# A change to a kernel

A Trainium2 kernel in raw Bass. Each change is traced through the code before it is run; then its result is given, and at the end why.

## The inputs

From the reference program:

~~~python
D_MODEL = 2048
BATCH = 1
SEQ = 256
DEPTH = 1
NUM_MIXERS = 2
EPS = 1e-6
ATT_HEAD_DIM = 64
ATT_Q_HEADS = D_MODEL // ATT_HEAD_DIM
ATT_KV_HEADS = ATT_Q_HEADS // 8
ATT_GROUP = ATT_Q_HEADS // ATT_KV_HEADS
WINDOW = 128
ATT_BLOCK = WINDOW
ROPE_THETA = 10000.0
QKV_WIDTH = (ATT_Q_HEADS + 2 * ATT_KV_HEADS) * ATT_HEAD_DIM
SSM_D_INNER = 2 * D_MODEL
SSM_HEAD_DIM = 64
SSM_HEADS = SSM_D_INNER // SSM_HEAD_DIM
SSM_GROUPS = 8
SSM_HEADS_PER_GROUP = SSM_HEADS // SSM_GROUPS
SSM_STATE = 128
SSM_CONV = 4
SSM_CHUNK = 256
SSM_CONV_DIM = SSM_D_INNER + 2 * SSM_GROUPS * SSM_STATE
SSM_IN_WIDTH = SSM_D_INNER + SSM_CONV_DIM + SSM_HEADS
SSM_NORM_GROUP = SSM_D_INNER // SSM_GROUPS
D_FF = -(-(8 * D_MODEL) // (3 * 256)) * 256
N_ATTN_LAYERS = (DEPTH + NUM_MIXERS - 1) // NUM_MIXERS
N_SSM_LAYERS = DEPTH // NUM_MIXERS
DEPTH_2 = 2
CHUNK = 64
N_A_LAYERS = DEPTH_2 // 2
N_B_LAYERS = DEPTH_2 - N_A_LAYERS
A_INNER = 2 * D_MODEL
A_HEADS = 8
A_DV = A_INNER // A_HEADS
def setup_inputs(seed=0):
    out = dict(first_inputs(seed))
    for name, value in second_inputs(seed + 1).items():
        if name != "x":
            out[name + "_2"] = value
    return out
def setup_inputs(seed=0):
    import zlib
    import numpy as np
    out = dict(_drawn_inputs(seed))
    spreads = {}
    factors = {'mixer_norm': 8.0,
     'ffn_norm': 5.032,
     'attn_q_norm': 8.0,
     'attn_k_norm': 8.0,
     'attn_sinks': 21.608,
     'g_post_2': 23.848,
     'a_conv_b_2': 64.0,
     'a_g_head_2': 31.608,
     'kv_ada_b_2': 17.595,
     'kv_g_2': 37.927,
     'ada_b_2': 6.431,
     'g_pre_2': 5.75,
     'a_conv_w_2': 3.17,
     'b_rel_2': 4.819}
    for name, (base, spread) in spreads.items():
        noise = np.random.default_rng([zlib.crc32(name.encode()), seed]).standard_normal(out[name].shape)
        drawn = base * np.exp(spread * noise) if base else spread * noise
        out[name] = jnp.asarray(drawn.astype(out[name].dtype))
    for name, factor in factors.items():
        out[name] = (out[name] * factor).astype(out[name].dtype)
    return out
~~~

## The kernel

This version passes the check below. Parts that the changes do not touch are left out, as marked.

~~~python
from contextlib import ExitStack
import numpy as np
import concourse.bass as bass
from concourse import mybir
F32 = mybir.dt.float32
F32R = mybir.dt.float32r
BF16 = mybir.dt.bfloat16
I32 = mybir.dt.int32
ALU = mybir.AluOpType
ACT = mybir.ActivationFunctionType
AX = mybir.AxisListType
D = 2048
# ... lines 13 to 25 left out
NROW = 208
# ... lines 27 to 29 left out
YT_ATT, YT_FFN, YT_MIX, YT_KV, YT_BAND = 0, (12, 20, 28), (34, 42), 50, 58
PAIRS = [(0, 0, 4), (1, 0, 2), (1, 2, 2)]
# ... lines 32 to 39 left out
    def wait_ge(self, sem, value):
        if value > self.met.get(id(sem), 0):
            self.met[id(sem)] = value
            self.engine.wait_ge(sem, value)
# ... lines 44 to 55 left out
def ticks(n):
    for _ in range(n):
        yield
# ... lines 59 to 120 left out
class Plan:
    def __init__(self, stream):
        self.stream = stream
        self.slot = {}
# ... lines 125 to 129 left out
        for i, (kind, what, _) in enumerate(stream):
            n[kind] += 1
            self.count[i] = n[kind]
            if kind == "G" or (kind == "A" and what[2] == 7):
# ... lines 134 to 136 left out
                self.slot[i] = slots
                slots += 1
        self.slots = slots
        self.lower = []
        self.batch = []
        p = gs = 0
        for g in range(slots):
            lo = p
            while p < len(stream) and (gs <= g + (LOOK if g >= 8 else 0) or p not in self.slot):
                gs += p in self.slot
# ... lines 147 to 149 left out
        for g in range(slots):
            lo = p
            while p < len(stream) and (gs <= g + (LOOK if g >= 64 else LOOK - 1 if g >= 8 else 0) or p not in self.slot):
                gs += p in self.slot
                p += 1
            self.lower.append(range(lo, p))
def score(plan):
    at = {"g": 0, "chunk": 0, "rows": 0}
    def half(g, name, k, j, par, first, last, need, ts, end):
        return ("half", g, j, name, 2 * k + j, par, first and j == 0, last and j == 1, need, ts, end if j else None)
    def unit(name, k, par, first, last, need):
# ... lines 161 to 164 left out
        yield ("slot", g)
        for j in range(2):
            yield half(g, name, k, j, par, first, last, need(2 * k + j, 1), (0, 1), "unit")
            if j == 1:
                at["g"] += 1
            yield ("tick",)
# ... lines 171 to 177 stand in the diff
                if j == 0:
                    yield from mid.get(n, ())
            yield ("tick",)
            yield from after.get(n, ())
        at["g"] += 4 * t
# ... lines 183 to 186 left out
    def banks(ver):
        return lambda kt, t: ver + (POS[4 * t + kt // 4] if kt < 8 else kt // 2 + 1)
    def done(kt, t):
        return 0
    def chunk(name, need=done, nk=8, after={}, k0=0):
        par = at["chunk"] % 2
        at["chunk"] += 1
        for k in range(k0, nk):
            yield from unit(name, k, par, k == 0, k == nk - 1, need)
            yield from after.get(k, ())
    def outproj(name, need, nk, out, cut=(), tail=2, after=({}, {}), split=None):
        pars = [at["chunk"] % 2, (at["chunk"] + 1) % 2]
        at["chunk"] += 2
        n0 = nk - tail
        edges = (0,) + cut + (n0,)
        for a, b in zip(edges, edges[1:]):
            for c in (0, 1):
                for k in range(a, b):
                    yield from unit(name, k, pars[c], k == 0, False, need)
        for c in (0, 1):
            for k in range(n0, nk):
                yield from unit(name, k, pars[c], False, k == nk - 1, need)
            yield ("out", out, c, pars[c], at["g"], (0, 1))
        for c in (2, 3):
            par = at["chunk"] % 2
            if c == 3 and split:
                at["chunk"] += 1
# ... lines 214 to 219 stand in the diff
                                 lambda: ("out", out, c, par, at["g"], (1,)))
            else:
                yield from chunk(name, need, nk, after[c - 2])
                yield ("out", out, c, par, at["g"], (0, 1))
    def norm_2(second_rows, second_out):
        g = at["g"]
        yield ("mean_x", 2, 0)
        yield ("upper", g + 1)
        yield ("upper", g + 2)
        yield ("scaled", 2, 0)
        yield ("scaled", 2, 1)
        yield from second_rows(mid={2: [("turned", 2, 0)]}, after={2: [("turned", 2, 1)]})
        yield ("shifted", 2, 0)
        yield ("upper_T", 2, 0)
        yield ("lower", g + 1)
        yield ("lower_T", 2, 0)
        yield ("shifted", 2, 1)
        yield ("upper_T", 2, 1)
        yield ("upper", g + 3)
        yield ("lower", g + 2)
        yield second_out()
# ... lines 241 to 252 stand in the diff
        yield ("mean_x", 3, 0)
# ... lines 254 to 298 stand in the diff
        yield ("gated", 1, 0, par)
        for c in range(4):
            yield ("post", 1, 0, c)
        yield from second_rows()
        yield second_out()
        yield ("mean_y", 1, 1)
        yield ("gated", 1, 1, par)
        for c in range(4):
            yield ("post", 1, 1, c)
    def last():
        return (at["chunk"] - 1) % 2, at["g"]
    yield ("turn", 0, 0, 0)
    after = {k: [("turn", 0, k + 1, 0)] for k in range(7)}
    after[2].append(("start", "rotary"))
    after[7] = [("square_in", 0)]
    yield from chunk("X", pairs(0), after=after)
    yield ("start", "kv") + last()
    for g in range(4):
        yield from chunk("X", after={1: [("square_in", 1)], 3: [("square_in", 2)], 4: [("square_in", 3)],
# ... lines 318 to 322 left out
    yield from outproj("Y", steps(YT_ATT), 8, "wo", cut=(4, 6), tail=1,
                       after=({1: turn[0:1], 3: turn[1:2], 5: turn[2:3], 7: turn[3:4]},
                              {2: turn[4:5], 5: turn[5:6]}))
    after = {1: [("stats", 1)] + turn[6:7], 2: turn[7:8]}
    need = pairs(8)
    for gi, (f0, n) in enumerate(FFN_GROUPS):
# ... lines 329 to 331 left out
        for f in range(n):
            yield from chunk("X", need, after=after)
            need, after = done, {}
            ends = [last()]
            yield ("start", "ffn", f0 + f, f, YT_FFN[gi], ends, free)
            yield from chunk("X")
            ends.append(last())
        yield from outproj("Y", pairs(YT_FFN[gi]), 2 * n, "down%d" % gi, split=norm_2 if gi == 2 else None)
    free = at["g"]
    for h in range(8):
# ... lines 342 to 348 stand in the diff
            if c == 0:
                yield ("start", "mix", h, ends, free)
        if h % 4 == 3:
            yield from outproj("Y", pairs(YT_MIX[h // 4]), 8, "aout%d" % (h // 4), split=norm_3 if h == 7 else None)
            free = at["g"]
# ... lines 354 to 360 stand in the diff
        yield from chunk("Y")
        yield ("start", "values", j) + last()
    free = at["g"]
    yield ("band_begin", at["g"])
    for j in range(4):
        yield from chunk("X", pairs(24) if j == 0 else done)
        for _ in range(4 if j else 0):
            yield ("tick",)
        yield ("start", "band", j, free) + last()
        yield from chunk("X")
        yield ("start", "gate_z", j) + last()
    yield from outproj("Y", pairs(YT_BAND), 8, "bout", split=last_rows)
def attention_steps(qready, at):
    begun = []
    k = 0
    while len(begun) < 12 or k <= begun[-1] + STEP_END:
        P = len(begun)
        if P < 12 and (not begun or k >= begun[-1] + (5 if P < 10 else 4)) and (P // 3, PAIRS[P % 3][0]) in qready:
            begun.append(k)
        for P, k0 in enumerate(begun):
            if k - k0 in at:
                at[k - k0](P)
# ... lines 383 to 395 left out
    pv(3)
STAT = {k: i + 1 for i, k in enumerate([0, 1, (2, 0), (2, 1), ("y0", 0), (3, 0), ("y0", 1), (3, 1), ("y1", 0), ("y1", 1)])}
SQUARES = {(2, 0): 19, (2, 1): 20, ("y0", 0): 27, (3, 0): 30, ("y0", 1): 31, (3, 1): 35, ("y1", 0): 42, ("y1", 1): 43}
ORDER = (0, 1, 4, 5, 2, 6, 3, 7)
# ... lines 400 to 406 stand in the diff
N_CONST = 10
TWO_PI = 2.0 * np.pi
MAGIC = 1.5 * 2.0 ** 23
def turn_parts():
    parts, rest = [], TWO_PI
    for bits in (5, 13, 21):
        q = float(np.floor(rest * 2.0 ** bits) / 2.0 ** bits)
        parts.append(q)
        rest -= q
    return parts + [float(np.float32(rest))]
TURN = turn_parts()
def build(nc, A, out):
    ctx = ExitStack()
    with ctx:
# ... lines 421 to 427 left out
        XTH = sb("XTH", [128, 16, 256], F32R)
        XTL = sb("XTL", [128, 16, 256], F32R)
        YTH = sb("YTH", [128, 16, 256], F32R)
        YTL = sb("YTL", [128, 16, 256], F32R)
        X = sb("X", [128, 2, 2048])
        YA = sb("YA", [128, 2, 2048])
        GG = sb("GG", [128, 2048])
# ... lines 435 to 449 left out
        PS = [ctx.enter_context(nc.psum_tensor(f"PS{i}", [128, 512], F32)) for i in range(8)]
        Gb = [[PS[0], PS[1]], [PS[2], PS[3]]]
# ... lines 452 to 457 left out
        s_cols, s_rows, s_pos, s_wg, s_z, s_out = (sem(f"s_{n}") for n in ("cols", "rows", "pos", "wg", "z", "out"))
# ... lines 459 to 461 left out
        s_const, s_rm, s_rst, s_v = (sem(f"s_{n}") for n in ("const", "rm", "rst", "v"))
        s_xh, s_xt, s_yh, s_yt = (sem(f"s_{n}") for n in ("xh", "xt", "yh", "yt"))
        s_ats, s_atv, s_raw, s_a2, s_rows_t = (sem(f"s_{n}") for n in ("ats", "atv", "raw", "a2", "rows_t"))
# ... lines 465 to 469 left out
        s_add, s_sq, s_sg, s_mid, s_ya, s_post = (sem(f"s_{n}") for n in ("add", "sq", "sg", "mid", "ya", "post"))
# ... lines 471 to 490 left out
        rows = ar(8368, NROW)
        posi = AR[:, 4418:4420].bitcast(I32)
        SCR = [acc.rearrange("p a k -> p (a k)"), ZG.rearrange("p a k -> p (a k)")]
        XN = ar(0, 4, 2, 512)
# ... lines 495 to 504 left out
        QS = ar(3072, 2, 512)
# ... lines 506 to 515 left out
        def weights_of(P):
            _, (t, _, n) = P // 3, PAIRS[P % 3]
# ... lines 518 to 544 left out
        Ut = YA[:, 0, 0:128]
        GS = YA[0:16, 0, 128:384]
        KT = YA[:, :, :].rearrange("p a (h k) -> p (a h) k", k=256)
# ... lines 548 to 558 left out
        def pieces(n, i, b, xs_):
            s, m = (POS[i] - 1) % 4, 512 // KTS[i]
            sc, sh = (COLS[VSC0], COLS[VSH0]) if n == 2 else (COLS[VSCK], COLS[VSHK])
            k0 = 4 * (i % 4) if i < 8 else 2 * (i - 8)
            return [(b[:, m * (x - xs_[0]):m * (x - xs_[0]) + m], AT[:, s, m * x:m * x + m],
                     mods[:, sc, k0 + x:k0 + x + 1], mods[:, sh, k0 + x:k0 + x + 1]) for x in xs_]
# ... lines 565 to 571 left out
        def tensor_program(e):
            w = Waits(e)
            tasks = Tasks()
            gfree = [[None, None], [None, None]]
            filled = [0] * 4
            freed = [None] * 4
# ... lines 578 to 585 stand in the diff
                filled[i] += counted
                TB[key] = (i, filled[i])
                return Tb[i], s_tf[i]
            def give(key, sem, value):
                i = TB[key][0]
                busy[i] = False
                turn_no[0] += 1
                since[i] = turn_no[0]
                freed[i] = (sem, value)
# ... lines 595 to 599 left out
            def turn_x(n, k):
                if n == 0:
                    return
                b, full = take(("norm", n, k))
                w.wait_ge(s_const, N_CONST)
                w.wait_ge(s_add, 2 * (k // 2) + 2)
                four_turns(b, lambda j, t: X[:, t, 256 * k + 128 * j:256 * k + 128 * j + 128], full)
                give(("norm", n, k), s_xt, 8 * n + k + 1)
            def turned(n, i):
                t, c = (i // 4, i % 4) if i < 8 else (1, (i - 8) // 2)
                w.wait_ge(s_xn, 8 * (n - 2) + NTH[4 * t + c])
                for key, xs_ in banks_of(n, i):
                    b, full = take(key)
                    for m, x in enumerate(xs_):
                        if i < 8:
                            o = e.transpose(b[:, 128 * m:128 * m + 128], XN[:, c, t, 128 * x:128 * x + 128], ident[:])
                            continue
                        f = 256 * (i % 2) + 128 * x
                        for r in range(2):
                            o = e.transpose(b[:, 256 * m + 128 * r:256 * m + 128 * r + 128], XN[:, c, r, f:f + 128],
                                            ident[:])
                    o.then_inc(full, 1)
                for key, _ in banks_of(n, i):
                    if n == 2:
                        give(key, s_xh, 16 + POS[i])
                    else:
                        give(key, s_raw, POS[i])
            def kv(par, g):
                gfree[par] = [(s_v1, 1), (s_v1, 2)]
                yield from ticks(16)
                for t in range(2):
                    b, full = take(("kd", t))
# ... lines 632 to 638 left out
            def attn_q(g, par, _):
                gfree[par] = [(s_qr, 2 * g + 1), (s_qr, 2 * g + 2)]
                yield from ticks(4)
                for t in range(2):
                    b, full = take(("q", g, t))
# ... lines 644 to 651 left out
            def attn_all():
                def score_(P):
                    g, (t, j0, n) = P // 3, PAIRS[P % 3]
                    k = 128 * (1 + t)
                    banks = [take(("s", P, a)) for a in range(2)]
# ... lines 657 to 666 left out
                def turn(P):
                    t, _, n = PAIRS[P % 3]
# ... lines 669 to 678 left out
                def pv(P):
                    g, (t, j0, n) = P // 3, PAIRS[P % 3]
                    b, _ = take(("o", P), False)
# ... lines 682 to 691 left out
            def ffn(f, slot, ver, ends, free):
# ... lines 693 to 699 left out
                for half in range(2):
                    b, full = take(("mid", f, half))
                    w.wait_ge(s_mid, 2 * f + 2)
                    four_turns(b, lambda j, t: MID[:, t, 128 * (2 * half + j):128 * (2 * half + j) + 128], full)
                    give(("mid", f, half), s_yt, ver + 2 * slot + half + 1)
                    yield
            def gates(_):
                b, full = take("gate")
# ... lines 708 to 722 left out
                b, full = take("gate_t")
# ... lines 724 to 730 left out
                b, full = take("gate_sum")
# ... lines 732 to 738 left out
                yield
                b, full = take("gate_c")
                w.wait_ge(s_gate, 6)
                for t in range(2):
# ... lines 743 to 749 stand in the diff
                    i = e.transpose(b[:, 8 * t:8 * t + 8], MM[:, 128 * t:128 * t + 128], ident[0:8, 0:8])
                i.then_inc(full, 1)
                give("gate_m", s_gate, 9)
                yield
            def mix(h, ends, free):
# ... lines 755 to 758 left out
                for half in range(2):
                    b, full = take(("qkT", h, half))
# ... lines 761 to 766 left out
                b, full = take(("decay", h))
# ... lines 768 to 775 left out
                b, full = take(("qk", h))
# ... lines 777 to 785 left out
                b, full = take(("den", h))
# ... lines 787 to 794 left out
                b, full = take(("num", h, 0))
                e.matmul(b[:, :], PM[:, 0:128], VV[:, 0], start=True, stop=True).then_inc(full, 1)
                yield
                b, full = take(("num", h, 1))
# ... lines 799 to 808 left out
                for half in range(2):
                    b, full = take(("mixT", h, half))
# ... lines 811 to 814 left out
            def to_T(key, n):
                yield from ticks(4)
                for half in range(2):
# ... lines 818 to 821 left out
                    give((key, n, half), s_kq, 2 * n + half + 1)
                    yield
            def keys(j, par, _):
                gfree[par] = [(s_qc0, j + 1), (s_qc1, j + 1)]
                yield from to_T("kT", j)
            def values(j, par, _):
# ... lines 828 to 832 left out
            def gate_z(j, par, _):
# ... lines 834 to 836 left out
            def band(j, free, par, _):
                gfree[par] = [(s_qc0, 4 + j + 1), (s_qc1, 4 + j + 1)]
                yield from to_T("qT", 4 + j)
                def score_(hh):
                    h, n = 4 * j + hh, 4 * j + hh
                    b, full = take(("bs", n))
# ... lines 843 to 846 left out
                def turn(hh):
                    n = 4 * j + hh
                    b, full = take(("bp", n))
# ... lines 850 to 854 left out
                def pv(hh):
                    n = 4 * j + hh
                    b, full = take(("bo", n))
# ... lines 858 to 868 left out
                for half in range(2):
                    b, full = take(("bT", j, half))
# ... lines 871 to 875 left out
            def out(what, c, par, _, ts):
                for t in ts:
                    if what in ("aout0", "aout1", "bout"):
                        n = ("aout0", "aout1", "bout").index(what)
                        gfree[par][t] = (s_ya, 8 * n + 2 * c + t + 1)
                    else:
                        added[0] += 1
                        gfree[par][t] = (s_add, added[0])
# ... lines 884 to 890 stand in the diff
                             ones[:].unsqueeze(1).to_broadcast([128, 4, 128]), start=True, stop=True)
                give(("warm", n_warm[0]), s_const, 2)
            def fold(g):
                v, c = plan.folds[g]
                b, _ = take(("fold", v, c), False)
                w.wait_ge(s_hi, g + 1)
                w.wait_ge(s_lo, g + 1)
                w.wait_ge(s_const, N_CONST)
# ... lines 899 to 904 left out
            kinds = {"kv": kv, "attn_q": attn_q, "attn_all": attn_all, "ffn": ffn, "gates": gates, "mix": mix,
                     "keys": keys, "values": values, "band": band, "gate_z": gate_z}
            warm(18)
            for what, *a in score(plan):
# ... lines 909 to 913 left out
                elif what in ("slot", "ready"):
# ... lines 915 to 917 left out
                elif what == "half":
                    g, j, name, kt, par, first, last, need, ts, end = a
                    TH, TL = (XTH, XTL) if name == "X" else (YTH, YTL)
# ... lines 921 to 924 left out
                    if need:
                        w.wait_ge(s_xt if name == "X" else s_yt, need)
                    for t in ts:
                        p, x, y = Gb[par][t][:, :], TH[:, kt, 128 * t:128 * t + 128], TL[:, kt, 128 * t:128 * t + 128]
# ... lines 929 to 935 left out
                elif what == "turned":
                    turned(*a)
                elif what == "warm":
                    warm(*a)
# ... lines 940 to 943 left out
        def scalar_program(e):
            w = Waits(e)
            tasks = Tasks()
            def full(key):
                i, n = TB[key]
                w.wait_ge(s_tf[i], n)
                return Tb[i]
            def filled(key):
# ... lines 952 to 979 left out
            def shifted(n, i):
                if not BY_ACT[n, i]:
                    return
                key, xs_ = banks_of(n, i)[0]
                b = full(key)
                w.wait_ge(s_sum, 2 if n == 2 else 4)
                if POS[i] > 4:
                    w.wait_ge(*((s_xt, 16 + POS[i] - 4) if n == 2 else (s_yt, YT_KV + POS[i] - 4)))
# ... lines 988 to 990 left out
            def raw(i):
                w.wait_ge(s_sum, 6)
                if i < 8:
                    t, c = i // 4, i % 4
                    dst = RAW[c][:, :, 128 * t:128 * t + 128]
                else:
                    dst = RAW[(i - 8) // 2][:, 2 * (i % 2):2 * (i % 2) + 2]
                m = 512 // KTS[i]
                for key, xs_ in banks_of(3, i):
                    b = full(key)
                    o = e.activation(dst[:, xs_[0]:xs_[-1] + 1],
                                     b[:, 0:m * len(xs_)].rearrange("p (a k) -> p a k", k=m), ACT.Copy)
                o.then_inc(s_raw, 1)
            def upper_T(n, i):
# ... lines 1005 to 1008 left out
                Y, done = (XTH, s_xh) if n == 2 else (YTH, s_yh)
                e.activation(operand(Y, i), shifted_of(i), ACT.Copy).then_inc(done, 1)
# ... lines 1011 to 1031 left out
            def kv(par, g):
                w.wait_ge(s_unit, g)
                for t in range(2):
                    e.activation(SQ2[:, 256 * t:256 * t + 256], Gb[par][t][:, 0:256], ACT.Square).then_inc(s_hsq, 1)
# ... lines 1036 to 1043 left out
            def attn_q(g, par, unit):
# ... lines 1045 to 1047 left out
                head_squares(Gb[par][1][:, :], 2 + 2 * g + 1)
# ... lines 1049 to 1084 left out
            def ffn(f, slot, ver, ends, free):
# ... lines 1086 to 1089 left out
                for t in range(2):
                    e.activation(SGT[:, t], Gb[ends[0][0]][t][:, :], ACT.Silu, scale=rst[:, t:t + 1]).then_inc(s_sg, 1)
                yield from ticks(21)
                for half in range(2):
                    s = 4 * slot + 2 * half
                    w.wait_ge(s_unit, free)
                    halves_T(("mid", f, half), (s, s + 1), None, None)
# ... lines 1097 to 1101 left out
            def gates(_):
                yield from ticks(11)
                b = full("gate")
                e.activation(GS, b[0:16, 0:256], ACT.Copy).then_inc(s_gact, 1)
                yield from ticks(2)
                w.wait_ge(s_gate, 3)
# ... lines 1108 to 1114 stand in the diff
            def mix(h, ends, free):
                at = lambda k, hh=h: NMV * hh + MV[k]
                w.wait_ge(s_unit, ends[0][1])
                if h:
                    w.wait_ge(*filled(("qkT", h - 1, 1)))
                e.activation(QK[:, 0], Gb[ends[0][0]][0][:, :], ACT.Copy).then_inc(s_mixa, 1)
# ... lines 1121 to 1135 left out
                e.activation(VV[:, 0], Gb[ends[1][0]][0][:, :], ACT.Copy).then_inc(s_mixa, 1)
# ... lines 1137 to 1148 left out
                for t in range(2):
                    e.activation(G1[:, t], Gb[ends[2][0]][t][:, :], ACT.Sigmoid).then_inc(s_mixa, 1)
                yield from ticks(16)
                w.wait_ge(s_unit, ends[3][1])
                e.activation(SG[:, 0:512], Gb[ends[3][0]][0][:, :], ACT.Sigmoid)
                e.activation(SG[:, 512:1024], Gb[ends[3][0]][1][:, :], ACT.Sigmoid).then_inc(s_mixa, 1)
# ... lines 1155 to 1161 left out
            def to_T(key, n, dst):
# ... lines 1163 to 1165 left out
                for half in range(2):
                    b = full((key, n, half))
# ... lines 1168 to 1174 left out
            def qc(n, par, g):
# ... lines 1176 to 1178 left out
                e.activation(QC[:, 0], Gb[par][0][:, :], ACT.Copy).then_inc(s_qc0, 1)
# ... lines 1180 to 1182 left out
            def values(j, par, g):
                w.wait_ge(s_unit, g)
                e.activation(V2[:, 0, 512 * j:512 * j + 512], Gb[par][0][:, :], ACT.Copy).then_inc(s_v20, 1)
                yield
            zdone = {}
            def gate_z(j, par, g):
# ... lines 1189 to 1192 left out
                for t in range(2):
                    e.activation(ZG[:, t], Gb[par][t][:, :], ACT.Silu).then_inc(s_z2, 1)
# ... lines 1195 to 1224 left out
            def out(what, c, par, g, ts):
                for t in ts:
# ... lines 1227 to 1229 left out
                    elif what in ("aout1", "bout"):
                        n = ("aout0", "aout1", "bout").index(what)
                        w.wait_ge(s_ya, 8 * n + 2 * c + t + 1)
# ... lines 1233 to 1238 left out
            def batch(g):
                for i in plan.batch[g]:
                    kind, what, _ = stream[i]
# ... lines 1242 to 1258 left out
            w.wait_ge(s_const, 5)
# ... lines 1260 to 1288 left out
        def vector_program(e):
# ... lines 1290 to 1298 left out
            def step(i):
                n_v[0] += 1
                i.then_inc(s_v, 1)
            def settle():
                w.wait_ge(s_v, n_v[0])
# ... lines 1304 to 1341 left out
            def scaled(n, i):
# ... lines 1343 to 1347 left out
            def shifted(n, i):
                if (n, i) not in AT_DVE:
                    return
                key, xs_ = banks_of(n, i)[-1]
                b = full(key)
                w.wait_ge(s_sum, 2 if n == 2 else 4)
                if POS[i] > 4:
                    w.wait_ge(*((s_xt, 16 + POS[i] - 4) if n == 2 else (s_yt, YT_KV + POS[i] - 4)))
# ... lines 1356 to 1358 left out
            def lower_T(n, i):
# ... lines 1360 to 1445 left out
            def kv(par, g):
# ... lines 1447 to 1462 left out
                for t in range(2):
                    turned = QS[:, t, 0:256]
# ... lines 1465 to 1475 left out
            def attn_q(g, par, unit):
                w.wait_ge(s_unit, unit)
                def turned(t):
# ... lines 1479 to 1485 left out
                    rope(Gb[par][t][:, :], 8, CGq, SGq, t, QS[:, t], number + 1).then_inc(s_q, 1)
# ... lines 1487 to 1499 left out
            def attn_all():
                def score_(P):
# ... lines 1502 to 1504 left out
                    w.wait_ge(s_const, N_CONST)
# ... lines 1506 to 1519 left out
                def scale(P):
# ... lines 1521 to 1523 left out
                    step(e.reciprocal(pair(u, 11, j0, n), pair(u, 7, j0, n)))
                    settle()
# ... lines 1526 to 1528 left out
                def pv(P):
                    g, (t, j0, n) = P // 3, PAIRS[P % 3]
                    b = Tb[TB["o", P][0]]
                    h, l = (Y[:, 4 * g + j0:4 * g + j0 + n, 128 * t:128 * t + 128] for Y in (YTH, YTL))
# ... lines 1533 to 1537 left out
            def ffn(f, slot, ver, ends, free):
                yield from ticks(16)
                par, g = ends[1]
                for t in range(2):
                    w.wait_ge(s_sg, 2 * f + t + 1)
                    w.wait_ge(s_unit, g)
                    if f:
                        w.wait_ge(*filled(("mid", f - 1, 1)))
                    e.scalar_tensor_tensor(out=MID[:, t], in0=Gb[par][t][:, :], scalar=rst[:, t:t + 1],
                                           in1=SGT[:, t], op0=ALU.mult, op1=ALU.mult).then_inc(s_mid, 1)
                yield from ticks(5)
                for half in range(2):
                    s = 4 * slot + 2 * half
                    lows_Y(("mid", f, half), (s, s + 1), None)
# ... lines 1552 to 1556 left out
            def gates(_):
# ... lines 1558 to 1560 left out
                e.tensor_tensor(gat, b[:, 0:32].rearrange("p (t c) -> p t c", t=2),
                                rows[:, RG:RG + 16].unsqueeze(1).to_broadcast([128, 2, 16]),
# ... lines 1563 to 1571 left out
                e.tensor_copy(gB, b[:, 0:16].rearrange("p (t c) -> p t c", t=2)).then_inc(s_gate, 1)
                w.wait_ge(s_gate, 5)
                e.tensor_tensor(gc, gat[:, :, 0:8], gB, ALU.subtract).then_inc(s_gate, 1)
                yield from ticks(2)
                b = full("gate_c")
# ... lines 1577 to 1583 stand in the diff
            def mix(h, ends, free):
                at = lambda k, hh=h: NMV * hh + MV[k]
                ata = lambda k: NMA * h + MA[k]
                par, g = ends[0]
                w.wait_ge(s_unit, g)
                if h:
                    w.wait_ge(*filled(("qkT", h - 1, 1)))
                e.tensor_copy(QK[:, 1], Gb[par][1][:, :]).then_inc(s_mix, 1)
                def conv(half, j):
# ... lines 1593 to 1596 left out
                    step(e.tensor_scalar(o, u, wt[3], cols[:, CCB + wcol:CCB + wcol + 1], ALU.mult, ALU.add))
                    for s in (1, 2, 3):
                        settle()
                        i = e.scalar_tensor_tensor(out=o[:, s:256], in0=u[:, 0:256 - s], scalar=wt[3 - s],
                                                   in1=o[:, s:256], op0=ALU.mult, op1=ALU.add)
                        if s < 3 or j == 0:
                            step(i)
# ... lines 1604 to 1629 left out
                e.tensor_copy(VV[:, 1], Gb[par][1][:, :]).then_inc(s_mix, 1)
# ... lines 1631 to 1634 left out
                step(e.tensor_tensor(d1, b[:, 0:2], thr[:, :, h], ALU.max))
                settle()
# ... lines 1637 to 1639 left out
                step(e.reciprocal(rr1, d1))
                yield from ticks(3)
                settle()
                w.wait_ge(s_mixa, ata("sn1"))
                step(e.tensor_tensor(q1, rr1, rr1, ALU.mult))
# ... lines 1645 to 1659 left out
                for t in range(2):
                    s = SG[:, 512 * t:512 * t + 512]
                    e.tensor_tensor(s, s, Gb[par][t][:, :], ALU.mult).then_inc(s_mix, 1)
# ... lines 1663 to 1674 left out
            def qc(n, par, g):
# ... lines 1676 to 1678 left out
                e.tensor_copy(QC[:, 1], Gb[par][1][:, :]).then_inc(s_qc1, 1)
# ... lines 1680 to 1682 left out
            def values(j, par, g):
                yield
                w.wait_ge(s_unit, g)
                e.tensor_copy(V2[:, 1, 512 * j:512 * j + 512], Gb[par][1][:, :]).then_inc(s_v21, 1)
# ... lines 1687 to 1691 left out
            def band(j, free, par, g):
# ... lines 1693 to 1695 left out
                def score_(hh):
# ... lines 1697 to 1708 left out
                    for c in (64, 320):
                        step(e.memset(s[0:64, c:c + 64], NEG))
                    settle()
                    for t in range(2):
                        i = e.tensor_reduce(sm2[:, n, t:t + 1], s[:, 128 * t:128 * t + 128 * (1 + t)], AX.X, ALU.max,
# ... lines 1714 to 1716 left out
                    step(e.reciprocal(sm2[:, n, 4:6], sm2[:, n, 2:4]))
# ... lines 1718 to 1736 left out
            def out(what, c, par, g, ts):
                w.wait_ge(s_rows_t if ts == (0,) else s_unit, g)
                for t in ts:
                    y, x = (Q[:, t, 512 * c:512 * c + 512] for Q in (YA, X))
                    p = Gb[par][t][:, :]
                    if what == "aout1":
                        e.tensor_tensor(y, y, p, ALU.add).then_inc(s_ya, 1)
                    elif what == "bout" and c == 3:
                        continue
                    elif what in ("aout0", "bout"):
                        e.tensor_copy(y, p).then_inc(s_ya, 1)
# ... lines 1748 to 1750 left out
                    return
                n_sq, n_row = (20, 0) if what == "aout1" else (35, 4)
                for t in range(2):
                    y = YA[:, t, 512 * c:512 * c + 512]
# ... lines 1755 to 1768 stand in the diff
                    w.wait_ge(s_post, 4)
                    step(e.tensor_tensor_reduce(XN[:, 3, 1], x, x, 1.0, 0.0, ALU.mult, ALU.add, ssx[:, 3:4]))
            def vector(v, m, h, n, s):
                dst = mods[:, COLS[v], m:m + 1]
# ... lines 1773 to 1796 left out
            freed = {}
            def batch(g):
                for i in plan.lower[g]:
                    kind, what, _ = stream[i]
                    s, n = i % NW, plan.count[i]
                    if kind == "G":
                        low(plan.slot[i], W[:, s])
# ... lines 1804 to 1807 left out
                    elif kind == "A":
# ... lines 1809 to 1812 left out
                        if k == 0:
                            if b in freed:
                                w.wait_ge(*freed[b])
                            step(e.tensor_scalar(a, W[:, s, 0], SC[:, 0:1], None, ALU.mult))
                        else:
                            w.wait_ge(s_ada, n - 1)
                            step(e.scalar_tensor_tensor(out=a, in0=W[:, s, 0], scalar=SC[:, 2 * k:2 * k + 1], in1=a,
                                                        op0=ALU.mult, op1=ALU.add))
                        settle()
                        e.scalar_tensor_tensor(out=a, in0=W[:, s, 1], scalar=SC[:, 2 * k + 1:2 * k + 2], in1=a,
                                               op0=ALU.mult, op1=ALU.add).then_inc(s_ada, 1)
                        if k == 7:
                            w.wait_ge(s_ada, n)
                            low(plan.slot[i], a)
                            freed[b] = (s_lo, plan.slot[i] + 1)
# ... lines 1828 to 1877 left out
        def gpsimd_program(e):
            w = Waits(e)
            for t, v in ((ident[:], 0.0), (onesf, 1.0), (mrow[:], 0.0), (mcT[:], 0.0),
                         (nhalf[:], -0.5)):
                e.memset(t, v).then_inc(s_const, 1)
            w.wait_ge(s_const, 5)
# ... lines 1884 to 1886 left out
            select(ident[:], ALU.not_equal, 1.0, [[-1, 128]], 1).then_inc(s_const, 1)
            select(mrow[:, 0:128], ALU.is_gt, NEG, [[1, 128]], -1).then_inc(s_const, 1)
            select(mrow[:, 128:256], ALU.is_ge, NEG, [[-1, 128]], 1).then_inc(s_const, 1)
            select(mcT[:], ALU.is_ge, NEG, [[1, 128]], -1).then_inc(s_const, 1)
            w.wait_ge(s_const, 9)
            e.tensor_copy(idb[:], ident[:]).then_inc(s_const, 1)
            w.wait_ge(s_const, N_CONST)
# ... lines 1894 to 1941 left out
        def sync_program(e):
            w = Waits(e)
            xd = A["x"][0].rearrange("(t p) d -> p t d", p=128)
            for i, (kind, what, src) in enumerate(stream):
                if i == 0:
                    e.dma_start(cols[:, 0:32], A["cols"][:, 0:32]).then_inc(s_gain, 16)
                if 10 <= i < 18:
                    q = i - 10
                    cs = slice(256 * q, 256 * q + 256)
                    e.dma_start(X[:, :, cs], xd[:, :, cs]).then_inc(s_rx[q], 16)
                if i >= NW:
                    k = i - NW
                    if stream[k][0] == "G":
                        w.wait_ge(s_lo, plan.slot[k] + 1)
# ... lines 1956 to 1964 left out
                if i == 4:
                    e.dma_start(rows, A["rows"].to_broadcast([128, NROW])).then_inc(s_rows, 16)
# ... lines 1967 to 1969 left out
            for t in range(2):
                for c in range(4):
                    w.wait_ge(s_post, 8 + 4 * t + c + 1)
                    cs = slice(512 * c, 512 * c + 512)
                    e.dma_start(od[:, t, cs], X[:, t, cs]).then_inc(s_out, 16)
# ... lines 1975 to 1977 left out
        def _(e):
            tensor_program(e)
        @block.sync
        def _(e):
            sync_program(e)
        @block.scalar
        def _(e):
            scalar_program(e)
        @block.vector
        def _(e):
            vector_program(e)
        @block.gpsimd
        def _(e):
# ... lines 1991 to 1997 left out
def kernel(**inputs):
    import concourse.bacc as bacc
    from concourse.bass_utils import run_bass_kernel_spmd as run
    I = {k: np.asarray(v) for k, v in inputs.items()}
# ... lines 2002 to 2011 left out
    rows = np.concatenate([I["attn_q_norm"][0], I["attn_k_norm"][0], invf, I["attn_sinks"][0], I["a_gate_b_2"][0]])
# ... lines 2013 to 2041 left out
~~~

## The check

Each version is built for the chip and then run in the instruction-level simulator with its race detector on. The run must end, and the outputs must be finite and agree with the reference within bounds. A version can fail by a data race, a semaphore race, a deadlock, NaN or inf, wrong values, a read of memory that it has not written, or a refusal by the build. The simulator fills memory that was never written with NaN and refuses most reads of bytes that still belong to an earlier tile.

## Change 1, to the kernel above

~~~diff
--- before.py
+++ after.py
@@ -171,7 +171,7 @@
     def rows(name, ks, par, nk, need, t, after={}, mid={}):
         for n, k in enumerate(ks):
             g = at["g"] + n
-            yield ("slot" if t == 0 and n == 0 else "ready", g)
+            yield ("ready", g)
             end = "unit" if t else "rows" if k == nk - 1 else None
             for j in range(2):
                 yield half(g, name, k, j, par, k == 0, k == nk - 1, need(2 * k + j, t), (t,), end)
@@ -214,6 +214,8 @@
                 for k in range(nk - 4):
                     yield from unit(name, k, par, k == 0, False, need)
                 at["rows"] += 1
+                yield ("upper", at["g"])
+                yield ("lower", at["g"])
                 yield from rows(name, range(nk - 4, nk), par, nk, need, 0)
                 yield ("out", out, c, par, at["rows"], (0,))
                 yield from split(lambda **at_: rows(name, range(nk - 4, nk), par, nk, need, 1, **at_),
@@ -241,12 +243,12 @@
         yield ("lower_T", 2, 1)
         yield ("lower", g + 3)
         yield ("mean_x", 2, 1)
-        yield from first_rows("X", 2, banks(16))
+        yield from first_rows()
     def norm_3(second_rows, second_out):
         g = at["g"]
+        yield ("gated", 0, 0, None)
         yield ("mean_y", 0, 0)
         yield ("upper", g + 1)
-        yield ("gated", 0, 0, None)
         for c in range(4):
             yield ("post", 0, 0, c)
         yield from second_rows()
@@ -254,45 +256,81 @@
         yield ("upper", g + 2)
         yield second_out()
         yield ("scaled", 3, 0)
-        yield ("warm", 12)
+        yield ("warm", 10)
         yield ("turned", 3, 0)
+        yield ("warm", 4)
         yield ("lower", g + 1)
-        yield ("mean_y", 0, 1)
-        yield ("gated", 0, 1, None)
         yield ("shifted", 3, 0)
         yield ("upper_T", 3, 0)
+        yield ("upper", g + 3)
+        yield ("mean_y", 0, 1)
         yield ("scaled", 3, 1)
         yield ("turned", 3, 1)
+        yield ("warm", 2)
         yield ("lower_T", 3, 0)
-        yield ("upper", g + 3)
-        yield ("lower", g + 2)
-        yield ("post", 0, 1, 0)
         yield ("shifted", 3, 1)
         yield ("upper_T", 3, 1)
-        yield ("post", 0, 1, 1)
+        yield ("lower", g + 2)
+        yield ("gated", 0, 1, None)
+        for c in range(4):
+            yield ("post", 0, 1, c)
         yield ("lower_T", 3, 1)
         yield ("lower", g + 3)
-        yield ("post", 0, 1, 2)
-        yield ("post", 0, 1, 3)
         yield ("mean_x", 3, 1)
-        yield from first_rows("Y", 3, banks(YT_KV))
-    def first_rows(name, n, need):
+        need = banks(YT_KV)
         g = at["g"]
         par = at["chunk"] % 2
-        raw = lambda *o: [("raw", i) for i in o] if n == 3 else []
+        yield ("upper", g)
+        yield from raw(0)
+        yield ("scaled", 3, 4)
+        yield ("lower", g)
+        yield ("scaled", 3, 5)
+        yield from rows("Y", range(4), par, 8, need, 0, after={1: [("warm", 8)], 2: [("turned", 3, 4)],
+                                                             3: [("turned", 3, 5)]})
+        yield from shift(3, 4)
+        yield from raw(1)
+        yield ("scaled", 3, 2)
+        yield ("scaled", 3, 6)
+        yield from shift(3, 5)
+        yield from raw(4)
+        yield from rows("Y", range(4), par, 8, need, 1, after={0: [("turned", 3, 12)], 3: [("turned", 3, 13)]})
+        yield from shift(3, 12)
+        yield ("upper", g + 1)
+        yield ("lower", g + 1)
+        yield ("upper", g + 2)
+        yield ("scaled", 3, 3)
+        yield ("scaled", 3, 7)
+        yield ("lower", g + 2)
+        yield from shift(3, 13)
+        yield from raw(5)
+        yield ("upper", g + 3)
+        yield ("lower", g + 3)
+    def raw(i):
+        yield ("raw", i)
+    def shift(n, i):
+        yield ("shifted", n, i)
+        yield ("upper_T", n, i)
+        yield ("lower_T", n, i)
+    def first_rows():
+        n, need = 2, banks(16)
+        g = at["g"]
+        par = at["chunk"] % 2
         fill = [[("upper", g + x), ("lower", g + x)] for x in range(4)]
-        begin = [("start", "gates", g)] if n == 2 else []
-        yield from rows(name, range(4), par, 8, need, 0, mid={3: [("turned", n, 4)]}, after={
+        yield from fill[0]
+        yield from rows("X", range(4), par, 8, need, 0, mid={3: [("turned", n, 4)]}, after={
             0: [("scaled", n, 4), ("scaled", n, 5)],
-            3: [("turned", n, 5), ("shifted", n, 4), ("upper_T", n, 4), ("scaled", n, 2), ("lower_T", n, 4)]
-            + raw(0, 1) + [("shifted", n, 5), ("upper_T", n, 5), ("scaled", n, 6), ("lower_T", n, 5)] + begin})
-        yield from rows(name, range(4), par, 8, need, 1, after={
-            0: fill[1] + raw(4, 5) + [("scaled", n, 3), ("scaled", n, 7), ("turned", n, 12)],
-            1: fill[2] + later(n, 12), 2: fill[3] + [("turned", n, 13)], 3: later(n, 13) + [("turned", n, 14)]})
-    def later(n, i):
-        return [("shifted", n, i), ("upper_T", n, i), ("lower_T", n, i)] + ([("raw", i)] if n == 3 else [])
-    def rest(name, n, need):
-        return chunk(name, need, k0=4, after={4: later(n, 14) + [("turned", n, 15)], 5: later(n, 15)})
+            3: [("turned", n, 5), ("shifted", n, 4), ("upper_T", n, 4), ("scaled", n, 2), ("lower_T", n, 4),
+                ("shifted", n, 5), ("upper_T", n, 5), ("scaled", n, 6), ("lower_T", n, 5), ("start", "gates", g)]})
+        yield from rows("X", range(4), par, 8, need, 1, after={
+            0: fill[1] + [("scaled", n, 3), ("scaled", n, 7), ("turned", n, 12)],
+            1: fill[2] + list(shift(n, 12)), 2: fill[3] + [("turned", n, 13)],
+            3: list(shift(n, 13)) + [("turned", n, 14)]})
+    def rest(n):
+        if n == 2:
+            return chunk("X", banks(16), k0=4, after={4: list(shift(2, 14)) + [("turned", 2, 15)], 5: shift(2, 15)})
+        return chunk("Y", banks(YT_KV), k0=4, after={
+            4: [("turned", 3, 14), ("raw", 12)] + list(shift(3, 14)), 5: [("turned", 3, 15), ("raw", 13)]
+            + list(shift(3, 15)), 6: [("raw", 14), ("raw", 15)]})
     def last_rows(second_rows, second_out):
         par = last()[0]
         yield ("mean_y", 1, 0)
@@ -342,7 +380,7 @@
         ends = []
         for c in range(4):
             if h == 0 and c == 0:
-                yield from rest("X", 2, banks(16))
+                yield from rest(2)
             else:
                 yield from chunk("X")
             ends.append(last())
@@ -354,7 +392,7 @@
     yield ("start", "second")
     for j in range(4):
         if j == 0:
-            yield from rest("Y", 3, banks(YT_KV))
+            yield from rest(3)
         else:
             yield from chunk("Y")
         yield ("start", "keys", j) + last()
@@ -400,7 +438,7 @@
 NTH = {i: n + 1 for n, i in enumerate(ORDER)}
 POS = {i: n + 1 for n, i in enumerate((0, 1, 4, 5, 12, 13, 14, 15))}
 BY_ACT = {(2, 0): 2, (2, 1): 4, (2, 4): 2, (2, 5): 4, (2, 12): 2, (2, 13): 2, (2, 14): 2, (2, 15): 2,
-          (3, 0): 4, (3, 1): 4, (3, 4): 2, (3, 5): 4, (3, 12): 2, (3, 13): 0, (3, 14): 2, (3, 15): 0}
+          (3, 0): 2, (3, 1): 4, (3, 4): 2, (3, 5): 4, (3, 12): 2, (3, 13): 2, (3, 14): 2, (3, 15): 2}
 KTS = {i: 4 if i < 8 else 2 for i in POS}
 AT_ACT = {x: n + 1 for n, x in enumerate(x for x in BY_ACT if BY_ACT[x])}
 AT_DVE = {x: n + 1 for n, x in enumerate(x for x in BY_ACT if BY_ACT[x] < KTS[x[1]])}
@@ -578,8 +616,8 @@
             busy = [False] * 4
             since = [0] * 4
             turn_no = [0]
-            def take(key, counted=True):
-                i = min((k for k in range(4) if not busy[k]), key=lambda k: since[k])
+            def take(key, counted=True, of=()):
+                i = min(of or (k for k in range(4) if not busy[k]), key=lambda k: since[k])
                 busy[i] = True
                 if freed[i]:
                     w.wait_ge(*freed[i])
@@ -743,7 +781,7 @@
                     i = e.transpose(b[0:8, 128 * t:128 * t + 128], gc[:, t], ident[:])
                 i.then_inc(full, 1)
                 give("gate_c", s_gate, 7)
-                yield from ticks(2)
+                yield from ticks(4)
                 b, full = take("gate_m")
                 w.wait_ge(s_gate, 8)
                 for t in range(2):
@@ -884,7 +922,7 @@
             n_warm = [0]
             def warm(n):
                 n_warm[0] += 1
-                b, _ = take(("warm", n_warm[0]), False)
+                b, _ = take(("warm", n_warm[0]), False, [k for k in range(4) if freed[k] == (s_const, 2)])
                 w.wait_ge(s_const, 2)
                 for _ in range(n):
                     e.matmul(b[:, :].rearrange("p (a k) -> p a k", k=128), ones[:],
@@ -1108,7 +1146,7 @@
                 e.activation(gt2, gt, ACT.Exp).then_inc(s_gact, 1)
                 w.wait_ge(s_gact, 3)
                 e.activation(gt, gt2, ACT.Ln, bias=onesf[:, 0:1]).then_inc(s_gact, 1)
-                yield from ticks(7)
+                yield from ticks(9)
                 w.wait_ge(s_gate, 9)
                 e.activation(thr, gt2, ACT.Exp, scale=-1.0).then_inc(s_gact, 1)
                 yield
@@ -1577,7 +1615,7 @@
                 e.tensor_copy(SG[0:8, 0:256], b[0:8, 0:256]).then_inc(s_gate, 1)
                 w.wait_ge(s_gate, 7)
                 e.tensor_tensor_scan(MM, SG[0:8, 0:256], SG[0:8, 0:256], 0.0, ALU.max, ALU.max).then_inc(s_gate, 1)
-                yield from ticks(2)
+                yield from ticks(4)
                 b = full("gate_m")
                 e.tensor_tensor(gt2, gB, b[:, 0:16].rearrange("p (t c) -> p t c", t=2), ALU.add).then_inc(s_gate, 1)
                 yield
@@ -1755,14 +1793,17 @@
                     w.wait_ge(s_sq, n_sq + 2 * c + t + 1)
                     w.wait_ge(s_row, n_row + c + 1)
                     step(e.tensor_tensor(y, y, GG[:, 512 * c:512 * c + 512], ALU.mult))
+            ZL = [XN[:, 3, 0], XN[:, 2, 1]]
             def gated(p, t, par):
-                y = YA[:, t, 1536:2048]
                 w.wait_ge(s_row, 4 * p + 4)
-                step(e.tensor_tensor(y, Gb[par][t][:, :] if p else y, GG[:, 1536:2048], ALU.mult))
+                if p == 0:
+                    w.wait_ge(s_ya, 15 + t)
+                settle()
+                step(e.tensor_tensor(ZL[t], Gb[par][t][:, :] if p else YA[:, t, 1536:2048], GG[:, 1536:2048], ALU.mult))
             def post(p, t, c):
                 w.wait_ge(s_rst, STAT["y%d" % p, t])
                 settle()
-                y, x = YA[:, t, 512 * c:512 * c + 512], X[:, t, 512 * c:512 * c + 512]
+                y, x = ZL[t] if c == 3 else YA[:, t, 512 * c:512 * c + 512], X[:, t, 512 * c:512 * c + 512]
                 e.scalar_tensor_tensor(out=x, in0=y, scalar=rst[:, t:t + 1], in1=x, op0=ALU.mult,
                                        op1=ALU.add).then_inc(s_post, 1)
                 if (p, t, c) == (0, 0, 3):
~~~

### Trace

1. The diff, in order.
- `rows`: "slot" becomes "ready" for every unit.
- `outproj` split: explicit `upper`/`lower` of g before the t=0 rows.
- `norm_2` calls `first_rows()`.
- `norm_3`: `gated` moves earlier, warms are split, the t=1 posts are grouped, the first rows are written inline.
- `raw`, `shift`, `first_rows`, `rest` are rewritten; their callers follow.
- `BY_ACT`: (3,0) 4→2, (3,13) 0→2, (3,15) 0→2.
- `take` gains `of`; `warm` passes the banks whose `freed` is `(s_const, 2)`.
- `gates`: two more ticks on PE, ACT and DVE.
- `gated`/`post`: the c=3 product goes to `ZL[t]`, in XN, instead of YA.

2. Does every t=0 row group still get its batch? `outproj` yields `upper`, `lower` at `at["g"]` before `rows(..., 0)`. `first_rows` yields `fill[0]`, and `norm_3` yields `upper g`, `lower g`. `at["g"] += 4 * t` leaves g unchanged by t=0, so the numbers agree. In `norm_2`, `norm_3` and `first_rows` the `upper` and `lower` of g+1 to g+3 each occur once. In norm_3's inline rows they now come after both row groups, whereas g+1 formerly came after t=1, k=0. The t=0 rows already needed units g to g+3 before batch g+1, so lookahead must supply them. The t=1 rows reuse the same four units and need nothing new. The handlers for "slot" are left out.

3. Can the earlier `upper g+3` in norm_3 block ACT on a DMA that waits for DVE? DVE has passed `lower g+1` by then. With equal lookahead the upper side leads by two slots, or three where LOOK-1 applies. A weight load waits for item i-NW. NW is left out, but a ring near three entries would contradict the lookahead depth. PE's `second_rows` precede this point, so the units they release do not depend on it.

4. Scaled and transposed order in norm 3. DVE runs scaled 0, 1, 4, 5, 2, 6, 3, 7, which is exactly `ORDER`. `turned` runs 0, 1, 4, 5, 12, 13, 14, 15. For 12 it waits for 8 + `NTH[6]` = 14 and for 14 for 8 + `NTH[7]` = 16. Each scaled piece is yielded before the transposes that need it.

5. Raw order and release. Raws run 0, 1, 4, 5, 12, 13, 14, 15, so `s_raw` counts 1..8 in step with `POS`. Releasing by `s_raw` alone is safe only if DVE has also finished its share of the bank. Every raw follows its own `upper_T` on ACT, which reads the whole shifted slot, DVE's half included. The exact wait is left out.

6. Transpose banks: call them a, b, c, d, oldest first.
- warm(10) takes a.
- turned(3,0) now has two keys: b, c, freed at s_raw 1.
- warm(4) finds a by `freed`. turned(3,1) takes d, freed at 2. warm(2) and warm(8) take a.
- turned(3,4), two keys: b, c; waits raw(0). ACT does raw(0) after `upper g`, independent of turned(3,4). Freed at 3.
- turned(3,5): d; waits raw(1). ACT needs shift(3,4) first, whose transposes PE has already issued. Freed at 4.
- turned(3,12): a, already free; freed at 5.
- turned(3,13): b; waits for 3 = raw(4), after shift(3,5), again already issued. Freed at 6.
- turned(3,14): c, waits 3. turned(3,15): d, waits 4 = raw(5), yielded before `rest`.
No cycle. A fold would rotate the banks; its placement is left out.

7. Can `of` select a busy bank? `take` does not clear `freed`, so a bank held by a task after a warm keeps `(s_const, 2)`. The norm-3 warms follow mix 7, whose transposes aout1 needed, and `turned` takes and gives within one call. No bank is held across these warms. If the initial warm bank has been overwritten, the list is empty and the old choice applies.

8. Y operand needs. t=0, kt 0..7 need POS 1 and 2: pieces (3,0), (3,1), done in the prefix. t=1, kt 0..7 need POS 3 and 4: shifts (3,4), (3,5), yielded before those rows. kt 8..15 need `kt // 2 + 1` = 5..8; 5 and 6 are shifted before `rest`, 7 and 8 at its k=4 and 5, before kt 12 and 14. `AT_ACT` and `AT_DVE` are rebuilt in the same processing order.

9. `gated`, p=0. It is now ahead of `mean_y`, whose wait formerly guarded the in-place overwrite against ACT's square. The product now goes to ZL, so YA is only read. Its writer is `out` for aout1, c=3: count 8·1+6+t+1 = 15+t, exactly `w.wait_ge(s_ya, 15 + t)`. GG is covered by `s_row` 4. `settle()` orders earlier step operations.

10. Are the ZL bytes free? `ZL[0]` is `XN[:, 3, 0]`, next written by scaled(3,3), after post(0,0,3) and `w.wait_ge(s_post, 4)`. `ZL[1]` is `XN[:, 2, 1]`, next written by scaled(3,6). That needs the (3,1) statistic, built from X after post(0,1,3). The DVE scratch `XN[:, 3, 1]` is neither slice. Older contents belong to norm 2 or mix; aout1's matmuls needed mix 7's output. For p=1, bout similarly needed all band outputs. Offsets of most other AR buffers are left out.

11. `gated`, p=1 reads one tensor from PSUM and GG from SBUF, a legal DVE pair as before, and `mean_y(1, t)` still precedes it. `post` settles before reading ZL and starts with all 128 partitions at quadrant 0.

12. Does raw(0), now earlier, overwrite something live? It lies after the t=1 posts and `mean_x` (3,1) in the schedule, and those ACT squares depend on the posts. RAW's placement is left out. `XN[:, 2]` cannot alias the RAW parts used, since it was already being read for piece 12 after raws 0 to 5.

13. `gates`: all three engines gain two ticks at the matching point: PE before gate_m, DVE before reading it, ACT before `s_gate` 9. ACT's printed ticks total 22; mix 0 reads `thr` far into its later chunks. No bank is held over the added ticks, because gate_c is given first.

14. Weighing. The riskiest access is the ZL product placed in XN ahead of `mean_y`. It is closed by the `s_ya` 15+t wait, the settles, and the data chain to scaled(3,3) and scaled(3,6). Bank rotation under s_raw shows no cycle. Residual risk lies in hidden aliases, folds and GG reuse. The forecast is a pass.

Verdict before the run: it passes the check (chance of passing: 82 in 100).

### Result

The version passed the check.

## Why change 1 passed

A near version failed with a data race:

~~~text
RaceCondition: Single-core race (core 0)
READ(YA) without proper synchronization with prior op WRITE(YA) which is DVE instruction #1922, but this READ is only synchronized with DVE instructions through #1921.
Prior Instruction I-22538 : DVE TensorTensor wait:S[s_rows_t]>=2 out=[dt.float32@YA_set+1536:[[4096, 128], [1, 512]]] in=[dt.float32@YA_set+1536:[[4096, 128], [1, 512]], dt.float32@PS0_set:[[512, 128], [1, 512]]] op=AluOpType.add  update:S[s_ya]++1
[cut]
~~~

From that version to this one:

~~~diff
--- before.py
+++ after.py
@@ -617,6 +617,6 @@
             since = [0] * 4
             turn_no = [0]
-            def take(key, counted=True):
-                i = min((k for k in range(4) if not busy[k]), key=lambda k: since[k])
+            def take(key, counted=True, of=()):
+                i = min(of or (k for k in range(4) if not busy[k]), key=lambda k: since[k])
                 busy[i] = True
                 if freed[i]:
@@ -923,5 +923,5 @@
             def warm(n):
                 n_warm[0] += 1
-                b, _ = take(("warm", n_warm[0]), False)
+                b, _ = take(("warm", n_warm[0]), False, [k for k in range(4) if freed[k] == (s_const, 2)])
                 w.wait_ge(s_const, 2)
                 for _ in range(n):
@@ -1797,4 +1797,6 @@
             def gated(p, t, par):
                 w.wait_ge(s_row, 4 * p + 4)
+                if p == 0:
+                    w.wait_ge(s_ya, 15 + t)
                 settle()
                 step(e.tensor_tensor(ZL[t], Gb[par][t][:, :] if p else YA[:, t, 1536:2048], GG[:, 1536:2048], ALU.mult))
~~~

The riskiest change is `gated` at `p == 0`. For t = 0 it now runs ahead of `mean_y` (for t = 1 it still follows `mean_y`) and reads `YA[:, t, 1536:2048]`, which the DVE itself has written in `out` with `e.tensor_tensor(y, y, p, ALU.add).then_inc(s_ya, 1)`. That add is not a step, so it raises `s_ya` and not `s_v`; with no step between it and the read, `settle()` says nothing about it. `w.wait_ge(s_row, 4 * p + 4)` concerns GG.

The new `w.wait_ge(s_ya, 15 + t)` closes the gap. For aout1 and c = 3 the count is 8·1 + 2·3 + t + 1: 15 for t = 0 and 16 for t = 1.

The near version lacks that wait. Its message names exactly such a write: a DVE add into YA at 1536 with `update:S[s_ya]++1`, followed by a read synchronized only through #1921, one short of #1922. The reader is not printed; it is likely `gated(0, 0, None)`.

Before the change, `mean_y` came first. Its body is left out, but ACT waits for `s_ya` at `8 * n + 2 * c + t + 1`, so completion likely reached the DVE through the squares.

The deciding rule comes from the message and agrees with the Trainium skill's VectorE page: program order and the DRAIN do not make a same-engine read after write safe. Moving the product to `ZL` also leaves YA intact for the squares.

On a chip. No chip run of this version is shown, and a pass in the simulator leaves that open.

The trace in hindsight. The forecast was right. Step 9 decided it: it found the writer in `out`, recounted 15 + t and noted that `settle()` orders earlier step operations. It tied the old `mean_y` order only to the overwrite against ACT's square, and left unsaid that this order likely also covered the DVE's own read after write, the hazard the near run reports. Steps 1 and 9 are false for t = 1: `("gated", 0, 1, None)` moves later, not earlier, and still follows `("mean_y", 0, 1)`; only the t = 0 call moves ahead of its `mean_y`. The bank rotation in step 6 and the counts in steps 4, 8 and 13 hold when recounted. Step 3 rested on the left-out ring size, step 5 on ACT's unseen wait, and steps 6, 10 and 12 on unseen fold placement and AR offsets. The pass settles these doubts for the simulator only.

To carry over. When a DVE read is moved ahead of a helper that waited on another engine, find the semaphore its producer actually raises: a `settle()` on `s_v` does not cover an earlier DVE write that increments `s_ya` when no step was issued after that write.
